# A change to a kernel

A Trainium2 kernel in raw Bass. Each change is traced through the code before it is run; then its result is given, and at the end why.

## The inputs

From the reference program:

~~~python
D_MODEL = 1024
BATCH = 1
SEQ = 512
DEPTH = 2
HEAD_DIM = 64
A_HEADS = 8
A_WIDTH = A_HEADS * HEAD_DIM
DILATED_PATTERNS = ((128, 1), (512, 4), (2048, 16))
DIL_BLOCK = 128
DIFF_HEADS = 4
DIFF_QK_WIDTH = 2 * DIFF_HEADS * HEAD_DIM
DIFF_V_DIM = 2 * HEAD_DIM
DIFF_V_WIDTH = DIFF_HEADS * DIFF_V_DIM
Q_BLOCK = 128
ATT_IN_WIDTH = 3 * A_WIDTH + 2 * DIFF_QK_WIDTH + DIFF_V_WIDTH
ATT_MIX_WIDTH = A_WIDTH + DIFF_V_WIDTH
ROPE_THETA = 10000.0
HGRN_EXPAND = 128
HGRN_HEADS = D_MODEL // HGRN_EXPAND
HGRN_KEY_DIM = HGRN_EXPAND
HGRN_VAL_DIM = D_MODEL // HGRN_HEADS
HGRN_FORGET_WIDTH = HGRN_HEADS * HGRN_KEY_DIM
HGRN_VAL_WIDTH = HGRN_HEADS * HGRN_VAL_DIM
REC_IN_WIDTH = 2 * HGRN_FORGET_WIDTH + 2 * HGRN_VAL_WIDTH
REC_MIX_WIDTH = HGRN_VAL_WIDTH
HGRN_CHUNK = 64
FFN_HIDDEN = (8 * D_MODEL + 3 * 256 - 1) // (3 * 256) * 256
N_ATT_LAYERS = (DEPTH + 1) // 2
N_REC_LAYERS = DEPTH // 2
NORM_EPS = 1e-6
NEG_INF = -1e30
_drawn_inputs = setup_inputs
def setup_inputs(seed: int = 0) -> dict:
    key = jax.random.key(seed)
    ks = jax.random.split(key, 12)
    def dense(k, shape, fan_in):
        return jax.random.normal(k, shape, jnp.float32) * fan_in ** -0.5
    x = jax.random.normal(ks[0], (BATCH, SEQ, D_MODEL), jnp.float32)
    norm_gains = 1.0 + 0.05 * jax.random.normal(ks[1], (DEPTH, 4, D_MODEL), jnp.float32)
    att_w_in = dense(ks[2], (N_ATT_LAYERS, D_MODEL, ATT_IN_WIDTH), D_MODEL)
    att_lambda = 0.1 * jax.random.normal(ks[3], (N_ATT_LAYERS, 4, HEAD_DIM), jnp.float32)
    att_subln = 1.0 + 0.05 * jax.random.normal(ks[4], (N_ATT_LAYERS, DIFF_V_DIM), jnp.float32)
    att_w_out = dense(ks[5], (N_ATT_LAYERS, ATT_MIX_WIDTH, D_MODEL), ATT_MIX_WIDTH)
    rec_w_in = dense(ks[6], (N_REC_LAYERS, D_MODEL, REC_IN_WIDTH), D_MODEL)
    rec_lower_bounds = 0.5 * jax.random.normal(ks[7], (N_REC_LAYERS, HGRN_FORGET_WIDTH), jnp.float32)
    rec_gnorm = 1.0 + 0.05 * jax.random.normal(ks[8], (N_REC_LAYERS, HGRN_VAL_DIM), jnp.float32)
    rec_w_out = dense(ks[9], (N_REC_LAYERS, REC_MIX_WIDTH, D_MODEL), REC_MIX_WIDTH)
    ffn_w_in = dense(ks[10], (DEPTH, D_MODEL, 2 * FFN_HIDDEN), D_MODEL)
    ffn_w_out = dense(ks[11], (DEPTH, FFN_HIDDEN, D_MODEL), FFN_HIDDEN)
    return {'x': x, 'norm_gains': norm_gains, 'att_w_in': att_w_in, 'att_lambda': att_lambda,
            'att_subln': att_subln, 'att_w_out': att_w_out, 'rec_w_in': rec_w_in,
            'rec_lower_bounds': rec_lower_bounds, 'rec_gnorm': rec_gnorm, 'rec_w_out': rec_w_out,
            'ffn_w_in': ffn_w_in, 'ffn_w_out': ffn_w_out}
def setup_inputs(seed=0):
    import zlib
    import numpy as np
    out = dict(_drawn_inputs(seed))
    spreads = {}
    factors = {'att_lambda': 6.858}
    for name, (base, spread) in spreads.items():
        noise = np.random.default_rng([zlib.crc32(name.encode()), seed]).standard_normal(out[name].shape)
        drawn = base * np.exp(spread * noise) if base else spread * noise
        out[name] = jnp.asarray(drawn.astype(out[name].dtype))
    for name, factor in factors.items():
        out[name] = (out[name] * factor).astype(out[name].dtype)
    return out
~~~

## The kernel

This version passes the check below. Parts that the changes do not touch are left out, as marked.

~~~python
from contextlib import ExitStack
import numpy as np
import concourse.bass as bass
from concourse import mybir
P = 128
F32 = mybir.dt.float32
F32R = mybir.dt.float32r
U8 = mybir.dt.uint8
ALU = mybir.AluOpType
ACT = mybir.ActivationFunctionType
AXX = mybir.AxisListType.X
D = 1024
T = 512
KT = D // P
TT = T // P
HD = 64
SCALE = HD ** -0.5
FFN = 2816
FT = FFN // P
UC = 256
EPS = 1e-6
LAMBDA_INIT = 0.8 - 0.6 * float(np.exp(-0.3 * 0.0))
BIG = 1e30
CH = 128
LEVELS = (64, 32, 16, 8, 4, 2, 1)
NL = len(LEVELS)
EXP_LN = "natural_log_exp_and_others"
ATT_IN = 0
ATT_OUT = ATT_IN + 12
FFN_IN = (ATT_OUT + 4, ATT_OUT + 4 + 22 + 12 + 16 + 4)
FFN_OUT = (FFN_IN[0] + 22, FFN_IN[1] + 22)
REC_IN = FFN_OUT[0] + 12
REC_OUT = REC_IN + 16
UNITS = FFN_OUT[1] + 12
C_GAIN, C_SUB, C_GN, C_LB, C_ALL = 0, 64, 65, 66, 74
class Steps:
    def __init__(self, sem, names):
        self.sem, self.names, self.k = sem, names, 0
        self.at = {n: k + 1 for k, n in enumerate(names)}
        assert len(self.at) == len(names)
    def wait(self, eng, name, i=0):
        eng.wait_ge(self.sem, i * len(self.names) + self.at[name])
    def done(self, ins, name):
        assert self.names[self.k % len(self.names)] == name, (name, self.names[self.k % len(self.names)])
        self.k += 1
        ins.then_inc(self.sem, 1)
def trunk(nc, x, norm_gains, att_w_in, att_lambda, att_subln, att_w_out, rec_w_in,
          rec_lower_bounds, rec_gnorm, rec_w_out, ffn_w_in, ffn_w_out,
          cos_t, sin_t, mask_a, mask_b, ident_in, level_masks, out):
    with ExitStack() as ctx:
        def sb(name, shape, dt=F32):
            return ctx.enter_context(nc.sbuf_tensor(name, shape, dt))
        def sem(name):
            return ctx.enter_context(nc.semaphore(name))
        def phase(*items):
            with ExitStack() as e:
                return [e.enter_context(nc.sbuf_tensor(n, s, d)) for n, s, d in items]
        bank = [ctx.enter_context(nc.psum_tensor(f"bank{i}", [P, T], F32)) for i in range(8)]
# ... lines 59 to 152 left out
        def weight_rows(w, k0, nk, col):
            return w.rearrange("(k p) n -> p k n", p=P)[:, k0:k0 + nk, bass.ds(col, UC)]
        def load(sp, pair, slot, src):
            if not (isinstance(pair, int) and pair == 0):
                sp.wait_ge(w_lo, pair * 2 + (slot - 1))
            nk = src.shape[1]
            sp.dma_start(raw[:, slot, 0:nk, :], src).then_inc(raw_in[slot], 16)
        def of_unit(w, slot, halves, part):
            if not halves:
                v = w[:, slot, :, :]
                return v if part is None else v[:, 4 * part:4 * part + 4, :]
            v = w[:, slot, :, :].rearrange("p k n -> p (k n)")
            if w is raw:
                v = v.rearrange("p (kh a x) -> p a kh x", a=2, x=HD // 2)
            else:
                v = v.rearrange("p (a kh x) -> p a kh x", a=2, x=HD // 2)
            n = v.shape[2] // 2
            return v if part is None else v[:, :, n * part:n * part + n, :]
        def split_hi(act, pair, slot, halves=False, part=None):
            if isinstance(pair, int) and pair * 2 + slot >= UNITS:
                return
            if not (isinstance(pair, int) and pair == 0):
                act.wait_ge(unit_done, pair * 2 + (slot - 1))
            act.wait_ge(raw_in[slot], pair * 16 + 16)
            a = nc.scalar.activation(of_unit(whi, slot, halves, part), of_unit(raw, slot, halves, part), ACT.Copy)
            if part != 0:
                a.then_inc(w_hi, 1)
        def split_lo(dve, pair, slot, halves=False, part=None):
            if isinstance(pair, int) and pair * 2 + slot >= UNITS:
                return
            dve.wait_ge(w_hi, pair * 2 + slot + 1)
            v = nc.vector.tensor_tensor(of_unit(wlo, slot, halves, part), of_unit(raw, slot, halves, part),
                                        fview(of_unit(whi, slot, halves, part)), ALU.subtract)
            if part != 0:
                v.then_inc(w_lo, 1)
# ... lines 188 to 225 left out
        def gain(row, c):
            return cols[:, C_GAIN + row * KT + c:C_GAIN + row * KT + c + 1]
        def tile_act(act, b, c):
            act.wait_ge(x_new, KT * b + c + 1)
            nc.scalar.activation(act_hi[:, c, :], xres[:, c, :], ACT.Copy, scale=gain(2 * b, c)).then_inc(x_hi, 1)
            if c >= 3:
                act.wait_ge(x_acc, 7 * b + c - 2)
            dst = xsq[:, :] if c == 0 else sq_ring[:, c % 2, :]
            nc.scalar.activation(dst, xres[:, c, :], ACT.Square).then_inc(x_sq, 1)
        def tile_lo(dve, b, c):
            dve.wait_ge(x_hi, KT * b + c + 1)
            nc.vector.scalar_tensor_tensor(out=act_lo[:, c, :], in0=xres[:, c, :], scalar=gain(2 * b, c),
                                           in1=fview(act_hi[:, c, :]), op0=ALU.mult,
                                           op1=ALU.subtract).then_inc(x_lo, 1)
        def squares_pool(pool, b):
            for c in range(1, KT):
                pool.wait_ge(x_sq, KT * b + c + 1)
                if c > 1:
                    pool.wait_ge(x_acc, 7 * b + c - 1)
                nc.gpsimd.tensor_tensor(xsq[:, :], xsq[:, :], sq_ring[:, c % 2, :], ALU.add).then_inc(x_acc, 1)
        def stat_pe(pe, b):
            pe.wait_ge(x_acc, 7 * (b + 1))
            nc.tensor.matmul(bank[4][:, :], ones[:, :], xsq[:, :], start=True, stop=True)
            for t in range(TT):
                mm = nc.tensor.matmul(bank[5][:, t:t + 1], xsq[:, t * P:(t + 1) * P], ones[:, 0:1],
                                      start=True, stop=True)
            mm.then_inc(stat_mm, 1)
        def stat_act(act, b):
            act.wait_ge(stat_mm, b + 1)
            nc.scalar.activation(ln_tmp[:, :], bank[4][:, :], ACT.Ln, scale=1.0 / D, bias=eps_col[:, :])
            nc.scalar.activation(lnT_tmp[:, :], bank[5][:, 0:TT], ACT.Ln, scale=1.0 / D,
                                 bias=eps_col[:, :]).then_inc(stat_ln, 1)
            act.wait_ge(stat_ln, b + 1)
            nc.scalar.activation(rB[:, :], ln_tmp[:, :], ACT.Exp, scale=-0.5)
            nc.scalar.activation(rT[:, :], lnT_tmp[:, :], ACT.Exp, scale=-0.5).then_inc(r_ready, 1)
        def mixer_evac_act(act, b, mix, unit, tile, banks):
            act.wait_ge(unit_done, unit + 1)
            for m in range(2):
                if not (isinstance(tile, int) and tile == 0):
                    act.wait_ge(m_acc, tile + (9 * (b - 1) + m))
                nc.scalar.activation(mix[:, bass.ds(tile + m, 1), :].rearrange("p a t -> p (a t)"),
                                     bank[banks + m][:, :], ACT.Copy)
                nc.scalar.activation(sq_ring[:, m, :], bank[banks + m][:, :], ACT.Square).then_inc(m_evac, 1)
        def mixer_zero_dve(dve, b):
            if b > 1:
                dve.wait_ge(m_mm, b - 1)
            nc.vector.memset(msq[:, :], 0.0).then_inc(m_acc, 1)
        def mixer_sum_dve(dve, b, tile):
            for m in range(2):
                dve.wait_ge(m_evac, tile + (KT * (b - 1) + m + 1))
                dve.wait_ge(m_acc, tile + (9 * (b - 1) + m + 1))
                nc.vector.tensor_tensor(msq[:, :], msq[:, :], sq_ring[:, m, :], ALU.add).then_inc(m_acc, 1)
        def post_pe(pe, b):
            pe.wait_ge(m_acc, 9 * b)
            nc.tensor.matmul(bank[4][:, :], ones[:, :], msq[:, :], start=True, stop=True).then_inc(m_mm, 1)
        def post_act(act, b):
            act.wait_ge(m_mm, b)
            nc.scalar.activation(ln_tmp[:, :], bank[4][:, :], ACT.Ln, scale=1.0 / D,
                                 bias=eps_col[:, :]).then_inc(m_ln, 1)
            act.wait_ge(m_ln, b)
            nc.scalar.activation(rM[:, :], ln_tmp[:, :], ACT.Exp, scale=-0.5).then_inc(rM_ready, 1)
            if b < 4:
                for c in range(KT):
                    tile_act(act, b, c)
        def post_dve(dve, b, mix):
            dve.wait_ge(rM_ready, b)
            for c in range(KT + 2):
                if c < KT:
                    nc.vector.scalar_tensor_tensor(out=mix[:, c, :], in0=mix[:, c, :], scalar=gain(2 * b - 1, c),
                                                   in1=rM[:, :], op0=ALU.mult, op1=ALU.mult).then_inc(m_scaled, 1)
                if 1 <= c <= KT:
                    dve.wait_ge(m_scaled, KT * (b - 1) + c)
                    nc.vector.tensor_tensor(xres[:, c - 1, :], xres[:, c - 1, :], mix[:, c - 1, :],
                                            ALU.add).then_inc(x_new, 1)
                if c >= 2 and b < 4:
                    tile_lo(dve, b, c - 2)
        block = ctx.enter_context(nc.Block())
        @block.sync
        def _(sp):
            for t in range(TT):
                sp.dma_start(x_in[:, t, :], x[0, t * P:(t + 1) * P, :]).then_inc(x_in_sem[t], 16)
            w = att_w_in[0]
            def stage(h, slot, into):
                r, q = h % 4, h % 2
                for half in range(2):
                    d = HD * q + 32 * half
                    sp.dma_start(qk_st[d:d + 32, slot, :, :],
                                 rope[32 * r:32 * r + 32, h // 4, :, half, :]).then_inc(into, 16)
            def att_load(u):
                if u < 12:
                    col = (0, 512, 256, 768, 1024, 1280, 1536, 2048, 2560, 1792, 2304, 2816)[u]
                    load(sp, u // 2, u % 2, weight_rows(w, 0, KT, col))
                else:
                    load(sp, u // 2, u % 2, weight_rows(att_w_out[0], 0, KT, (u - ATT_OUT) * UC))
            def stage(h, slot, into):
                row, q = h % 4, h % 2
                for half in range(2):
                    d = HD * q + 32 * half
                    sp.dma_start(qk_st[d:d + 32, slot, :, :],
                                 rope[32 * row:32 * row + 32, h // 4, :, half, :]).then_inc(into, 16)
            def stage_a(h):
                if h == 4:
                    sp.wait_ge(rope_out, 8)
                sp.wait_ge(sc_done, 4 * (h - 1))
                stage(h, 0, qk_in[h % 2])
            def stage_b(d):
                if d == 0:
                    sp.wait_ge(rope_out, 12)
                elif d == 1:
                    sp.wait_ge(sc_done, 32)
                elif d == 2:
                    sp.wait_ge(rope_out, 16)
                if d >= 2:
                    sp.wait_ge(sc_done, 32 + 8 * (d - 1))
                for q in range(2):
                    stage(8 + 2 * d + q, (d + 1) % 2, qd_in[(d + 1) % 2])
            for u in range(6):
                att_load(u)
            sp.wait_ge(rope_out, 4)
            stage(0, 0, qk_in[0])
            stage(1, 0, qk_in[1])
            for u in (6, 7, 8):
                att_load(u)
            stage_a(2)
            att_load(9)
            stage_a(3)
            stage_a(4)
            att_load(10)
            stage_a(5)
            stage_a(6)
            att_load(11)
            stage_a(7)
            stage_b(0)
            att_load(12)
            stage_b(1)
            att_load(13)
            stage_b(2)
            stage_b(3)
            att_load(14)
            att_load(15)
            for layer in range(2):
                w1, w2 = ffn_w_in[layer], ffn_w_out[layer]
                with sp.Fori(0, FFN // UC) as i:
                    load(sp, i + FFN_IN[layer] // 2, 0, weight_rows(w1, 0, KT, i * UC))
                    load(sp, i + FFN_IN[layer] // 2, 1, weight_rows(w1, 0, KT, i * UC + FFN))
                with sp.Fori(0, 2) as i:
                    for v in range(6):
                        m, kc = divmod(v, 3)
                        load(sp, i * 3 + (FFN_OUT[layer] // 2 + v // 2), v % 2,
                             weight_rows(w2, 8 * kc, min(8, FT - 8 * kc), i * (2 * UC) + m * UC))
                if layer == 0:
                    w = rec_w_in[0]
                    with sp.Fori(0, 2) as i:
                        for s in range(2):
                            load(sp, i + REC_IN // 2, s, weight_rows(w, 0, KT, i * (2 * UC) + (2 * D + s * UC)))
                    sp.wait_ge(m_mm, 2)
                    sp.dma_start(qb_sb[:, :, :].rearrange("p a t -> p (a t)")[:, 0:NL * P], level_masks).then_inc(rmask_in, 16)
                    with sp.Fori(0, 4) as i:
                        for s in range(2):
                            load(sp, i + (REC_IN // 2 + 2), s, weight_rows(w, 0, KT, i * UC + s * D))
                    with sp.Fori(0, 2) as i:
                        for s in range(2):
                            load(sp, i + (REC_IN // 2 + 6), s, weight_rows(w, 0, KT, i * (2 * UC) + (3 * D + s * UC)))
                    with sp.Fori(0, 2) as i:
                        for s in range(2):
                            load(sp, i + REC_OUT // 2, s, weight_rows(rec_w_out[0], 0, KT, i * (2 * UC) + s * UC))
            for half in range(2):
                sp.wait_ge(y_copied, 4 * half + 4)
                cs = slice(half * T, half * T + T)
                sp.dma_start(out[0].rearrange("(a p) d -> p a d", p=P)[:, :, cs], y_out[:, :, cs]).then_inc(y_out_sem, 16)
            sp.wait_ge(y_out_sem, 32)
        H_STEPS_T = ["keT0", "keT1", "diag0", "diag1"] + [f"lev{l}_{a}" for l in range(NL) for a in range(2)] \
            + ["u0", "u1", "o0", "o1"]
        H_STEPS_S = ["diag0", "diag1"] + [f"lev{l}_{a}" for l in range(NL) for a in range(2)]
        EV = ["qgate", "forget", "key", "scan", "dke", "d0", "qb", "ke", "d1", "mq0", "d2", "mq1", "d3",
              "mq2", "mq3", "d4", "d5", "mq4", "d6", "mq5", "mq6"]
        EA = ["qe", "ql", "qs", "fe", "fl", "fs", "g", "eb", "ebl", "eke"] \
            + [f"{x}{l}" for l in range(NL) for x in ("et", "es")]
        ev, ea = Steps(hg_v, EV), Steps(hg_a, EA)
        ep = Steps(hg_p, [f"mk{l}" for l in range(NL)])
        ht, hs = Steps(hg_t, H_STEPS_T), Steps(hg_s, H_STEPS_S)
        hk = Steps(hg_k, ["keT0", "keT1", "ocopy0", "osq0", "ocopy1", "osq1"])
        ho = Steps(hg_o, [f"s{c}_{a}" for a in range(2) for c in range(1, 4)] + ["ss0", "ss1"])
        qf = REC_IN // 2 + 2
        bw = Steps(bw_done, ["rinv", "ratio", "w"])
        bn = Steps(bn_v, ["s2", "ss", "ss_eps", "o"])
        bna = Steps(bn_a, ["sq", "ln", "r"])
        FV = ["g0", "g1", "u0", "h0", "u1", "h1", "lo0", "lo1"]
        FA = ["s0", "s1", "hi0", "hi1"]
        fvs = [Steps(v, FV) for v in ffn_v]
        fas = [Steps(v, FA) for v in ffn_a]
        A_ITEMS, ITEMS = 32, 48
        def scores_of_step(m):
            if m + 3 < A_ITEMS:
                return [m + 3]
            b = m + 2 - A_ITEMS
            return [A_ITEMS + 2 * b, A_ITEMS + 2 * b + 1] if 0 <= b < 16 else []
        def score(n):
            if n < A_ITEMS:
                return n // 4, n // 4 % 2, n % 4, 2 + n // 4 % 2
            d, q = divmod(n - A_ITEMS, 8)
            return d, q % 2, q // 2, 2 * (d % 2) + q % 2
        UNIT_K = ((0, 1), (2, 3), (4,), (5, 6), (7,), ())
        def unit_of_step(m):
            return (6 + m // 6, UNIT_K[m % 6]) if m < 30 else (11, UNIT_K[m - 32]) if 32 <= m < 38 else (None, ())
        def evac_of_step(m):
            return 6 + m // 6 if m in (5, 11, 17, 23, 29) else 11 if m == 37 else None
        ROPE_UNITS = {0: (0, 0), 1: (0, 1), 2: (1, 0), 3: (1, 1), 6: (2, 0), 7: (2, 1), 9: (3, 0), 10: (3, 1)}
        ROPE_AT = {u: n for n, u in enumerate(ROPE_UNITS)}
        V_UNITS = (4, 5, 8, 11)
        HI_AT = {0: 7, 5: 8, 11: 9, 17: 10, 23: 11, 29: 12, 37: 13}
        def split_of_step(m, lag):
            for half in range(2):
                if m - lag - half in HI_AT:
                    return HI_AT[m - lag - half], half
            return None
        OUT_AT = {38: 0, 39: 1, 40: 2, 41: 3, 42: 4, 44: 5, 47: 6}
        OUT_BANK = (6, 7, 6, 7, 3, 3, 3, 3)
        def copied(eng, m):
            if m >= A_ITEMS:
                eng.wait_ge(pT_act, 24 + m - A_ITEMS + 1)
            elif m % 4 == 3:
                eng.wait_ge(pT_dve, m // 4 + 1)
            else:
                eng.wait_ge(pT_act, 3 * (m // 4) + m % 4 + 1)
        @block.tensor
        def _(pe):
            mm = nc.tensor.matmul
            tr = nc.tensor.transpose
            pe.wait_ge(ident_in_sem, 16)
            pe.wait_ge(small_in, 16 * 5)
            tr(bank[7][:, 0:C_ALL], colsrc[0:C_ALL, :], ident[0:C_ALL, 0:C_ALL]).then_inc(colsT, 1)
            for c in range(KT):
                if c >= 4:
                    pe.wait_ge(x_new, c - 3)
                for t in range(TT):
                    if c == 0:
                        pe.wait_ge(x_in_sem[t], 16)
                    last = tr(bank[c % 4][:, t * P:(t + 1) * P], x_in[:, t, c * P:(c + 1) * P], ident[:, :])
                last.then_inc(xT_done, 1)
            pe.wait_ge(setup, 1)
            pe.wait_ge(lam_v, 3)
            mm(bank[6][:, 0:1], ones[0:1, :], lam_s[0:1, 4:5], start=True, stop=True).then_inc(lam_t, 1)
            for u in range(4):
                unit_features(pe, u // 2, u % 2, KT, act_hi, act_lo, 2 * (u % 2), rope_cols=True,
                              ready=(x_lo, 0) if u == 0 else None,
                              free=(x_new, 8) if u < 2 else (qk_evac, u - 1))
                if u == 0:
                    stat_pe(pe, 0)
            def scores(n):
                head, sub, i, _ = score(n)
                if n < A_ITEMS:
                    slot = 0
                    if i == 0:
                        pe.wait_ge(qk_in[sub], 32 * (head // 2 + 1))
                else:
                    slot = (head + 1) % 2
                    if i == 0 and sub == 0:
                        pe.wait_ge(qd_in[slot], 64 * (head // 2 + 1))
                if n >= 3:
                    pe.wait_ge(neg_done, n - 2)
                h = slice(HD * sub, HD * sub + HD)
                mm(bank[n % 3][:, 0:(i + 1) * P], qk_st[h, slot, 0, i * P:(i + 1) * P],
                   qk_st[h, slot, 1, 0:(i + 1) * P], start=True, stop=True).then_inc(sc_done, 1)
            def transposes(m):
                if m < A_ITEMS:
                    pe.wait_ge(p_done, m + 1)
                    slot = m % 4
                else:
                    bw.wait(pe, "w", m - A_ITEMS)
                    slot = 2 * (m % 2)
                if m:
                    copied(pe, m - 1)
                if m - 1 in OUT_AT and OUT_AT[m - 1] >= 4:
                    pe.wait_ge(oa_lo, OUT_AT[m - 1] + 1)
                for k in range(m % 4 + 1):
                    last = tr(bank[3][:, k * P:(k + 1) * P], prob[:, slot, k * P:(k + 1) * P], ident[:, :])
                last.then_inc(pT_done, 1)
            def values(m):
                copied(pe, m)
                h, i = divmod(m, 4)
                if m < A_ITEMS:
                    width, col = HD, h * HD
                    if i == 0 and h >= 2:
                        pe.wait_ge(o_done, h - 1)
                else:
                    d = h - 8
                    width, col = P, 512 + d * P
                    if i == 0 and d < 2:
                        pe.wait_ge(o_done, 7 + d)
                    elif i == 0:
                        bn.wait(pe, "o", d - 2)
                    if m == A_ITEMS + 8:
                        pe.wait_ge(v_evac, 4)
                for k in range(i + 1):
                    last = mm(bank[4 + h % 2][:, i * width:(i + 1) * width], probT[:, m % 2, k * P:(k + 1) * P],
                              vtok[:, k, col:col + width], start=k == 0, stop=k == i)
                last.then_inc(pv_done, 1)
            def output_tile(c):
                if c < 4:
                    src = oA[c]
                    if c == 0:
                        pe.wait_ge(v_evac, 4)
                    pe.wait_ge(o_done, 2 * c + 2)
                else:
                    src = oB
                    bn.wait(pe, "o", c - 4)
                    copied(pe, ITEMS - 1 if c == 7 else {4: 42, 5: 44, 6: 47}[c])
                if c >= 2:
                    pe.wait_ge(oa_lo, c - 1 if c < 4 else c)
                for i in range(TT):
                    last = tr(bank[OUT_BANK[c]][:, i * P:(i + 1) * P], src[:, i, :], ident[:, :])
                last.then_inc(oT_done, 1)
            for u in (4, 5):
                unit_tokens(pe, u // 2, u % 2, 4 + 2 * (u % 2), free=((r_ready, 1), (lam_v, 4))[u - 4])
                if u == 4:
                    pe.wait_ge(qk_evac, 4)
                    for n in range(3):
                        scores(n)
            pe.wait_ge(v_evac, 1)
            for m in range(ITEMS):
                unit, ks = unit_of_step(m)
                half = 0
                def projections(ks):
                    for k in ks:
                        free = None
                        if k == 0:
                            before = unit - 1
                            free = (qk_evac, ROPE_AT[before] + 1) if before in ROPE_AT else (v_evac, V_UNITS.index(before) + 1)
                        if unit in ROPE_AT:
                            unit_features(pe, unit // 2, unit % 2, 1, act_hi, act_lo, 6, k0=k, w0=k, first=k == 0,
                                          last=k == KT - 1, rope_cols=True, free=free, part=k < KT - 1)
                        else:
                            unit_tokens(pe, unit // 2, unit % 2, 6, free=free, ks=(k,))
                transposes(m)
                for n in scores_of_step(m):
                    scores(n)
                projections(ks[0:1])
                if m:
                    if m == 1:
                        pe.wait_ge(v_evac, 2)
                    values(m - 1)
                projections(ks[1:])
                if m in OUT_AT:
                    output_tile(OUT_AT[m])
                if m >= 42:
                    unit_features(pe, ATT_OUT // 2, 0, 1, act_hi, act_lo, 6, ready=(oa_lo, 0), k0=m - 42, w0=m - 42,
                                  first=m == 42, last=False, part=True, free=(oa_lo, 4))
            values(ITEMS - 1)
            def out_projection(base, ready, b):
                for u in range(4):
                    banks = 2 * (u % 2)
                    if base == ATT_OUT and u == 0:
                        for k in (6, 7):
                            if k == 7:
                                output_tile(7)
                            unit_features(pe, base // 2, 0, 1, act_hi, act_lo, 6, ready=ready, k0=k, w0=k,
                                          first=False, last=k == 7, part=k == 6)
                        continue
                    unit_features(pe, base // 2 + u // 2, u % 2, KT, act_hi, act_lo, banks,
                                  ready=ready if u == 0 else None,
                                  free=(m_evac, KT * (b - 1) + 2 * (u - 1)) if u >= 2 else None)
                post_pe(pe, b)
            def ffn(layer):
                b = 1 + 2 * layer
                fv = fvs[layer]
                def pair(i):
                    peeled = isinstance(i, int)
                    for s in range(2):
                        unit_features(pe, i + FFN_IN[layer] // 2, s, KT, act_hi, act_lo, 2 * s,
                                      ready=(x_lo, KT * b) if peeled and s == 0 else None,
                                      free=None if peeled else (fv.sem, i * len(fv.names) - (len(fv.names) - fv.at["g1" if s == 0 else "u1"])))
                        if peeled and s == 0:
                            stat_pe(pe, b)
# ... lines 600 to 624 left out
            def qf_pair(j):
                for s in range(2):
                    unit_features(pe, j + (REC_IN // 2 + 2), s, KT, act_hi, act_lo, 2 * s,
                                  free=(rv_evac, 3 + s) if isinstance(j, int) else (s_qf, j * 2 + (s - 1)))
# ... lines 629 to 667 left out
            def gates(u, free):
                unit_tokens(pe, REC_IN // 2 + 6 + u // 2, u % 2, 2 * (u % 2), free=free)
            def gated_transposes(u):
                pe.wait_ge(g_mul, 8 * (u + 1))
                for h in range(2):
                    if 2 * u + h >= 2:
                        pe.wait_ge(gT_lo, 2 * u + h - 1)
                    for t in range(TT):
                        last = tr(bank[4 + h][:, t * P:(t + 1) * P], og[:, u % 2, t, h * P:(h + 1) * P], ident[:, :])
                    last.then_inc(gT_done, 1)
# ... lines 678 to 713 left out
            def level_keys(j):
                for l, L in enumerate(LEVELS):
                    ea.wait(pool, f"es{l}", j)
                    if l >= 4:
                        ht.wait(pool, f"lev{l - 4}_1", j)
                    elif not isinstance(j, int):
                        ht.wait(pool, f"lev{l + 4 if l < 3 else 3}_1", j - 1)
                    v = lambda ap: ap.rearrange("p a t -> p (a t)").rearrange("p (b h t) -> p b h t", h=2, t=L)[:, :, 0, :]
                    ep.done(g.tensor_tensor(v(m_sb[:, l % 4]), v(e_sb[:, l % 2]), v(k_sb[:, :, :]), ALU.mult), f"mk{l}")
# ... lines 723 to 727 left out
        def _(act):
            A = nc.scalar.activation
# ... lines 730 to 749 left out
            def evac_qk(u, banks):
                n = ROPE_AT[u]
                act.wait_ge(unit_done, u + 1)
                if n:
                    act.wait_ge(rope_out, 2 * n)
                for h in range(2):
                    last = A(rtmp[:, h, :], bank[banks + h][:, :], ACT.Copy)
                last.then_inc(qk_evac, 1)
# ... lines 758 to 762 left out
            def tokens_evac(u, unit, dst, base, count, stat, banks, tiles=range(TT)):
                act.wait_ge(r_ready, stat + 1)
                act.wait_ge(unit_done, unit + 1)
                for t in tiles:
                    last = A(dst[:, t, base:base + UC], bank[banks + 2 * (u % 2) + t // 2][:, (t % 2) * UC:(t % 2 + 1) * UC],
                             ACT.Copy, scale=rT[:, t:t + 1])
                last.then_inc(count, 1)
            def exponential(n):
                _, _, i, row = score(n)
                act.wait_ge(neg_done, n + 1)
                if n >= 4:
                    act.wait_ge(pT_done, n - 3 if n < A_ITEMS + 4 else A_ITEMS + (n - A_ITEMS) // 2 - 1)
                A(prob[:, n % 4, 0:(i + 1) * P], negs[:, n % 4, 0:(i + 1) * P], ACT.Exp, scale=-1.0,
                  bias=nmax[:, row, i:i + 1], accum_out=rsum[:, row, i:i + 1]).then_inc(p_done, 1)
            def copy_pT(m):
                N = (m % 4 + 1) * P
                act.wait_ge(pT_done, m + 1)
                if m >= 2:
                    act.wait_ge(pv_done, m - 1)
                A(probT[:, m % 2, 0:N], bank[3][:, 0:N], ACT.Copy).then_inc(pT_act, 1)
            def output_hi(c):
                act.wait_ge(oT_done, c + 1)
                A(act_hi[:, c, :], bank[OUT_BANK[c]][:, :], ACT.Copy,
                  scale=1.0 if c < 4 else lam_s[:, 6:7]).then_inc(oa_hi, 1)
            def norm_squares(d):
                act.wait_ge(pv_done, A_ITEMS + 4 * (d + 1))
                bna.done(A(osq[:, :], bank[4 + d % 2][:, :], ACT.Square), "sq")
            def norm_root(d):
                bn.wait(act, "ss_eps", d)
                bna.done(A(oss[:, 1, :], oss[:, 0, :], ACT.Ln, scale=1.0 / P), "ln")
                bna.wait(act, "ln", d)
                bna.done(A(oss[:, 2, :], oss[:, 1, :], ACT.Exp, scale=-0.5), "r")
# ... lines 795 to 799 left out
            for m in range(ITEMS):
# ... lines 801 to 815 left out
                elif d >= 0 and phase_ == 1:
                    norm_root(d)
                if m in OUT_AT:
                    output_hi(OUT_AT[m])
            norm_squares(3)
            norm_root(3)
            output_hi(7)
            def out_projection(base, b, mix):
                for u in range(4):
                    if u == 2 or u == 0 and base != ATT_OUT:
                        split_hi(act, base // 2 + u // 2, 1)
                    mixer_evac_act(act, b, mix, base + u, 2 * u, 6 if base == ATT_OUT and u == 0 else 2 * (u % 2))
                    if u % 2 == 0:
                        split_hi(act, base // 2 + u // 2 + 1, 0)
                post_act(act, b)
# ... lines 831 to 851 left out
                def six_units(i):
                    for v in range(6):
                        m, kc = divmod(v, 3)
                        if v % 2 == 0:
                            split_hi(act, i * 3 + (base + v // 2), 1)
                        if kc == 2:
                            mixer_evac_act(act, b + 1, mix_ffn, i * 6 + (FFN_OUT[layer] + v), i * 4 + 2 * m, 2 * m)
                        if v % 2 == 0:
                            split_hi(act, i * 3 + (base + v // 2 + 1), 0)
# ... lines 861 to 882 left out
            def level_exps(j, ls):
                for l in ls:
                    ev.wait(act, f"d{l}", j)
                    for x, h, sgn in (("et", 1, 1.0), ("es", 0, -1.0)):
                        v = blocks(e_sb[:, l % 2], LEVELS[l])[:, :, h, :]
                        ea.done(A(v, v, ACT.Exp, scale=sgn), f"{x}{l}")
# ... lines 889 to 912 left out
                    v = bank[6 + a][:, :].rearrange("p (c t) -> p c t", c=TT)
                    hk.done(A(ro[:, :, bass.ds(j * UC + a * P, P)], v, ACT.Copy), f"ocopy{a}")
                    if a:
                        ho.wait(act, "ss0", j)
                    elif not isinstance(j, int):
                        pass
                    hk.done(A(r_sq[:, :], bank[6 + a][:, :], ACT.Square), f"osq{a}")
            split_hi(act, qf, 1)
            split_hi(act, qf + 1, 0)
            with act.Fori(1, 4) as j:
                split_hi(act, j + qf, 1)
                gates_and_decays(j - 1)
                split_hi(act, j + (qf + 1), 0)
                heads(j - 1)
            split_hi(act, qf + 4, 1)
            gates_and_decays(3)
            split_hi(act, qf + 5, 0)
            heads(3)
            ho.wait(act, "ss1", 3)
            A(r_rs[:, 1, :, :], r_rs[:, 0, :, :], ACT.Ln, scale=1.0 / P, bias=eps_col[:, :]).then_inc(rrs_a, 1)
            act.wait_ge(rrs_a, 1)
            A(r_rs[:, 2, :, :], r_rs[:, 1, :, :], ACT.Exp, scale=-0.5).then_inc(rrs_a, 1)
            def gate_silu(u):
                act.wait_ge(unit_done, REC_IN + 12 + u + 1)
                if u >= 2:
                    act.wait_ge(g_mul, 8 * (u - 1))
                for t in range(TT):
                    A(gate[:, u % 2, t, :], bank[2 * (u % 2) + t // 2][:, (t % 2) * UC:(t % 2 + 1) * UC],
                      ACT.Silu, scale=rT[:, t:t + 1]).then_inc(g_silu, 1)
            gate_silu(0)
            split_hi(act, qf + 5, 1)
            gate_silu(1)
            gate_silu(2)
            split_hi(act, qf + 6, 0)
            gate_silu(3)
            for c in range(KT):
                act.wait_ge(gT_done, c + 1)
                A(act_hi[:, c, :], bank[4 + c % 2][:, :], ACT.Copy, scale=cols[:, C_GN:C_GN + 1]).then_inc(gT_hi, 1)
            act.preload_act_table_set(EXP_LN)
            out_projection(REC_OUT, 3, mix_rec)
            ffn(1)
            for c in range(KT):
                act.wait_ge(yT_done, c + 1)
                b = (0, 1, 2, 3, 5, 6, 7, 4)[c]
                A(y_out[:, :, c * P:(c + 1) * P], bank[b][:, :].rearrange("p (a f) -> p a f", a=TT), ACT.Copy).then_inc(y_copied, 1)
        @block.vector
        def _(dve):
            V = nc.vector
            TTo, STT, TS = V.tensor_tensor, V.scalar_tensor_tensor, V.tensor_scalar
            turn = [0]
            def waited(dve):
                turn[0] += 1
                k = turn[0] % 8
                V.memset(pad[:, k:k + 1], 0.0)
            dve.wait_ge(small_in, 16 * 5)
            TTo(lam_in[0:1, 0, :], lam_in[0:1, 0, :], lam_in[0:1, 1, :], ALU.mult)
            TTo(lam_in[0:1, 2, :], lam_in[0:1, 2, :], lam_in[0:1, 3, :], ALU.mult).then_inc(lam_v, 1)
            dve.wait_ge(lam_v, 1)
            V.tensor_reduce(lam_s[0:1, 0:2], lam_in[0:1, :, :].rearrange("p (a b) d -> p a b d", b=2)[:, :, 0, :],
                            axis=AXX, op=ALU.add).then_inc(lam_v, 1)
            for c in range(KT + 1):
                if c < KT:
                    dve.wait_ge(xT_done, c + 1)
                    V.tensor_copy(xres[:, c, :], bank[c % 4][:, :]).then_inc(x_new, 1)
                if c >= 1:
                    tile_lo(dve, 0, c - 1)
                if c == 2:
                    split_lo(dve, 0, 0, True)
            dve.wait_ge(lam_a, 1)
            STT(out=lam_s[0:1, 4:5], in0=lam_s[0:1, 2:3], scalar=LAMBDA_INIT, in1=lam_s[0:1, 3:4],
                op0=ALU.add, op1=ALU.subtract).then_inc(lam_v, 1)
            dve.wait_ge(lam_t, 1)
            TS(lam_s[:, 5:6], bank[6][:, 0:1], -1.0, None, ALU.mult)
            dve.wait_ge(colsR, 1)
            TS(lam_s[:, 6:7], cols[:, C_SUB:C_SUB + 1], 1.0 - LAMBDA_INIT, None, ALU.mult).then_inc(lam_v, 1)
            split_lo(dve, 0, 1, True)
            dve.wait_ge(r_ready, 1)
            dve.wait_ge(rope_in, 32)
            TTo(cosr[:, :], cosr[:, :], rB[:, :], ALU.mult)
            TTo(sinr[:, :], sinr[:, :], rB[:, :], ALU.mult).then_inc(rope_tab, 1)
            dve.wait_ge(rope_tab, 1)
            def rotate(u, step):
                n = ROPE_AT[u]
                tab = (sinr, cosr)[step][:, :].unsqueeze(1).to_broadcast([P, 2, T])
                if step == 0:
                    dve.wait_ge(qk_evac, n + 1)
                else:
                    dve.wait_ge(rope_mul, 2 * n + 1)
                dst = rtmp[:, 2:4, :] if step == 0 else rtmp[:, 0:2, :]
                TTo(dst, rtmp[:, 0:2, :], tab, ALU.mult).then_inc(rope_mul, 1)
            for u in range(4):
                split_lo(dve, (u + 2) // 2, u % 2, u + 2 in ROPE_AT)
                rotate(u, 0)
                rotate(u, 1)
            def negated(n):
                _, _, i, row = score(n)
                N, msk = (i + 1) * P, mskA if n < A_ITEMS else mskB
                dve.wait_ge(sc_done, n + 1)
                if n >= 4:
                    dve.wait_ge(p_done, n - 3)
                waited(dve)
                V.tensor_tensor_reduce(out=negs[:, n % 4, 0:N], in0=bank[n % 3][:, 0:N], in1=msk[:, T - N:T],
                                       scale=-SCALE, scalar=3e38, op0=ALU.add, op1=ALU.min,
                                       accum_out=nmax[:, row, i:i + 1]).then_inc(neg_done, 1)
            def copy_pT(m):
                dve.wait_ge(pT_done, m + 1)
                dve.wait_ge(pv_done, m - 1)
                V.tensor_copy(probT[:, m % 2, :], bank[3][:, :]).then_inc(pT_dve, 1)
            def head_out(h):
                row = 2 + h % 2
                dve.wait_ge(p_done, 4 * (h + 1))
                V.reciprocal(rinv[:, row, :], rsum[:, row, :]).then_inc(rinv_done, 1)
                dve.wait_ge(rinv_done, h + 1)
                dve.wait_ge(pv_done, 4 * (h + 1))
                TTo(oA[h // 2][:, :, HD * (h % 2):HD * (h % 2 + 1)], by_block(bank[4 + h % 2][:, 0:TT * HD]),
                    rinv[:, row, :].unsqueeze(2).to_broadcast([P, TT, HD]), ALU.mult).then_inc(o_done, 1)
            def weights(b):
                d, i = divmod(b, 4)
                N, q = (i + 1) * P, 2 * (d % 2)
                s0, r1 = rsum[:, q, i:i + 1], rinv[:, q + 1, i:i + 1]
                p0, p1 = prob[:, 2 * (b % 2), 0:N], prob[:, 2 * (b % 2) + 1, 0:N]
                dve.wait_ge(p_done, A_ITEMS + 2 * b + 2)
                bw.done(V.reciprocal(r1, rsum[:, q + 1, i:i + 1]), "rinv")
                bw.wait(dve, "rinv", b)
                bw.done(STT(out=r1, in0=s0, scalar=lam_s[:, 5:6], in1=r1, op0=ALU.mult, op1=ALU.mult), "ratio")
                bw.wait(dve, "ratio", b)
                bw.done(STT(out=p0, in0=p1, scalar=r1, in1=p0, op0=ALU.mult, op1=ALU.add), "w")
            def norm_sum(d):
                bna.wait(dve, "sq", d)
                s0 = rsum[:, 2 * (d % 2), :]
                bn.done(TTo(oss[:, 2, :], s0, s0, ALU.mult), "s2")
                bn.done(V.tensor_reduce(oss[:, 0, :], by_block(osq[:, :]), axis=AXX, op=ALU.add), "ss")
                bn.wait(dve, "ss", d)
                bn.done(STT(out=oss[:, 0, :], in0=oss[:, 2, :], scalar=EPS * P, in1=oss[:, 0, :],
                            op0=ALU.mult, op1=ALU.add), "ss_eps")
            def norm_out(d):
                bna.wait(dve, "r", d)
                if d:
                    dve.wait_ge(oT_done, 4 + d)
                bn.done(TTo(oB, by_block(bank[4 + d % 2][:, :]),
                            oss[:, 2, :].unsqueeze(2).to_broadcast([P, TT, P]), ALU.mult), "o")
            def output_lo(c):
                dve.wait_ge(oa_hi, c + 1)
                STT(out=act_lo[:, c, :], in0=bank[OUT_BANK[c]][:, :], scalar=1.0 if c < 4 else lam_s[:, 6:7],
                    in1=fview(act_hi[:, c, :]), op0=ALU.mult, op1=ALU.subtract).then_inc(oa_lo, 1)
            dve.wait_ge(lam_v, 4)
            dve.wait_ge(masks_in, 32)
            split_lo(dve, 3, 0, True)
            for n in range(3):
                negated(n)
            for m in range(ITEMS):
                if m < A_ITEMS and m % 4 == 3:
                    copy_pT(m)
                if A_ITEMS - 1 <= m < ITEMS - 1:
                    weights(m + 1 - A_ITEMS)
                for n in scores_of_step(m):
                    negated(n)
                for step in range(2):
                    if evac_of_step(m - step) in ROPE_AT:
                        rotate(evac_of_step(m - step), step)
                if m <= A_ITEMS and m % 4 == 0 and m:
                    head_out(m // 4 - 1)
                if split_of_step(m, 2):
                    u, half = split_of_step(m, 2)
                    split_lo(dve, u // 2, u % 2, u in ROPE_AT, half)
                d, phase_ = divmod(m - A_ITEMS - 4, 4)
                if d >= 0 and phase_ == 0:
                    norm_sum(d)
                if m in OUT_AT:
                    output_lo(OUT_AT[m])
                if d >= 0 and phase_ == 2:
                    norm_out(d)
            norm_sum(3)
            norm_out(3)
            output_lo(7)
            def out_projection(base, b, mix):
                mixer_zero_dve(dve, b)
                for u in range(4):
                    if u % 2 == 0:
                        if u == 2 or base != ATT_OUT:
                            split_lo(dve, base // 2 + u // 2, 1)
                        split_lo(dve, base // 2 + u // 2 + 1, 0)
                    mixer_sum_dve(dve, b, 2 * u)
                post_dve(dve, b, mix)
            def ffn(layer):
                b = 1 + 2 * layer
                fv, fa = fvs[layer], fas[layer]
                base = FFN_IN[layer] // 2
                def pair(i):
                    split_lo(dve, i + base, 1)
                    if isinstance(i, int):
                        dve.wait_ge(r_ready, b + 1)
                    dve.wait_ge(unit_done, i * 2 + (FFN_IN[layer] + 1))
                    for m in range(2):
                        if not isinstance(i, int):
                            fv.wait(dve, f"lo{m}", i - 1)
                        fv.done(TTo(f_g[:, m, :], bank[m][:, :], rB[:, :], ALU.mult), f"g{m}")
                    split_lo(dve, i + (base + 1), 0)
                    dve.wait_ge(unit_done, i * 2 + (FFN_IN[layer] + 2))
                    for m in range(2):
                        if m:
                            fv.wait(dve, "h0", i)
                        elif not isinstance(i, int):
                            fv.wait(dve, "h1", i - 1)
                        fv.done(TTo(f_u[:, :], bank[2 + m][:, :], rB[:, :], ALU.mult), f"u{m}")
                        fv.wait(dve, f"u{m}", i)
                        fa.wait(dve, f"s{m}", i)
                        fv.done(TTo(f_g[:, m, :], f_g[:, m, :], f_u[:, :], ALU.mult), f"h{m}")
                    for m in range(2):
                        fa.wait(dve, f"hi{m}", i)
                        dst, hi = (t[:, bass.ds(i * 2 + m, 1), :].rearrange("p a t -> p (a t)") for t in (hid_lo, hid_hi))
                        fv.done(TTo(dst, f_g[:, m, :], fview(hi), ALU.subtract), f"lo{m}")
                pair(0)
                with dve.Fori(1, FFN // UC) as i:
                    pair(i)
                mixer_zero_dve(dve, b + 1)
                base = FFN_OUT[layer] // 2
                def six_units(i):
                    for v in range(6):
                        m, kc = divmod(v, 3)
                        if v % 2 == 0:
                            split_lo(dve, i * 3 + (base + v // 2), 1)
                        if kc == 2:
                            mixer_sum_dve(dve, b + 1, i * 4 + 2 * m)
                        if v % 2 == 0:
                            split_lo(dve, i * 3 + (base + v // 2 + 1), 0)
                if layer == 0:
                    with dve.Fori(0, 2) as i:
                        six_units(i)
                else:
                    six_units(0)
                    six_units(1)
                post_dve(dve, b + 1, mix_ffn)
            out_projection(ATT_OUT, 1, mix_att)
            ffn(0)
            lbc = cols[:, C_LB:C_LB + 8]
            TTo(lb[:, 0, :], lbc, lbc, ALU.subtract).then_inc(lb_v, 1)
            split_lo(dve, REC_IN // 2, 1)
            dve.wait_ge(lb_a, 1)
            V.reciprocal(lb[:, 2, :], lb[:, 1, :]).then_inc(lb_v, 1)
            dve.wait_ge(lb_v, 2)
            TTo(lb[:, 1, :], lb[:, 1, :], lb[:, 2, :], ALU.mult).then_inc(lb_v, 1)
            dve.wait_ge(lb_v, 3)
            TTo(lb[:, 3, :], lb[:, 1, :], lb[:, 1, :], ALU.subtract).then_inc(lb_v, 1)
            dve.wait_ge(lb_v, 4)
            TS(lb[:, 4, :], lb[:, 3, :], -1.0, 1.0, ALU.mult, ALU.add).then_inc(lb_v, 1)
            split_lo(dve, REC_IN // 2 + 1, 0)
            split_lo(dve, REC_IN // 2 + 1, 1)
            split_lo(dve, REC_IN // 2 + 2, 0)
            flat = lambda ap: ap.rearrange("p a t -> p (a t)")
            blocks = lambda ap, L: flat(ap).rearrange("p (b h t) -> p b h t", h=2, t=L)
            chunks = lambda ap: flat(ap).rearrange("p (c t) -> p c t", t=CH)
            def qf_evac(j):
                for s, dst in ((0, q_sb), (1, k_sb)):
                    dve.wait_ge(unit_done, j * 2 + (REC_IN + 4 + s + 1))
                    for a in range(2):
                        last = TTo(dst[:, a, :], bank[2 * s + a][:, :], rB[:, :], ALU.mult)
                    last.then_inc(s_qf, 1)
            def diff(j, l):
                L = LEVELS[l]
                if l >= 2:
                    ev.wait(dve, f"mq{l - 2}", j)
                    ep.wait(dve, f"mk{l - 2}", j)
                else:
                    ev.wait(dve, "scan", j)
                v = flat(b_sb[:, :, :]).rearrange("p (b t) -> p b t", t=2 * L)
                ev.done(TTo(flat(e_sb[:, l % 2]).rearrange("p (b t) -> p b t", t=2 * L), v,
                            v[:, :, L - 1:L].to_broadcast([P, 2 * T // (2 * L), 2 * L]), ALU.subtract), f"d{l}")
            def queries(j, l):
                ea.wait(dve, f"et{l}", j)
                if l >= 4:
                    ht.wait(dve, f"lev{l - 4}_1", j)
                v = lambda ap: blocks(ap, LEVELS[l])[:, :, 1, :]
                ev.done(TTo(v(m_sb[:, l % 4]), v(e_sb[:, l % 2]), v(q_sb[:, :, :]), ALU.mult), f"mq{l}")
            def gates_and_decays(j):
                ea.wait(dve, "qs", j)
                ev.done(STT(out=flat(q_sb[:, :, :]), in0=flat(q_sb[:, :, :]), scalar=float(P) ** -0.5,
                            in1=flat(e_sb[:, 0]), op0=ALU.mult, op1=ALU.mult), "qgate")
                ea.wait(dve, "fs", j)
                for a in range(2):
                    col = lambda r: lb[:, r, bass.ds(j * 2 + a, 1)]
                    last = TS(e_sb[:, 1, a, :], e_sb[:, 1, a, :], col(4), col(3), ALU.mult, ALU.add)
                ev.done(last, "forget")
                ev.wait(dve, "forget", j)
                ev.done(TS(flat(k_sb[:, :, :]), flat(e_sb[:, 1]), -1.0, 1.0, ALU.mult, ALU.add), "key")
                ea.wait(dve, "g", j)
                dve.wait_ge(setup, 3)
                ev.done(V.tensor_tensor_scan(flat(b_sb[:, :, :]), rzero[:, :], flat(e_sb[:, 1]), 0.0,
                                             ALU.mult, ALU.add), "scan")
                ev.wait(dve, "scan", j)
                ev.done(TTo(chunks(ke_sb[:, :, :]), chunks(b_sb[:, :, :]),
                            chunks(b_sb[:, :, :])[:, :, CH - 1:CH].to_broadcast([P, 2 * TT, CH]), ALU.subtract), "dke")
                diff(j, 0)
                ea.wait(dve, "eb", j)
                ev.done(TTo(flat(qb_sb[:, :, :]), flat(qb_sb[:, :, :]), flat(q_sb[:, :, :]), ALU.mult), "qb")
                ea.wait(dve, "eke", j)
                ev.done(TTo(flat(ke_sb[:, :, :]), flat(ke_sb[:, :, :]), flat(k_sb[:, :, :]), ALU.mult), "ke")
                diff(j, 1)
                queries(j, 0)
                diff(j, 2)
                queries(j, 1)
                diff(j, 3)
                queries(j, 2)
                queries(j, 3)
            def select(j, name, l, a):
                ht.wait(dve, name, j)
                v = lambda ap: ap.rearrange("p (c t) -> p c t", t=CH)
                if l is None:
                    hs.done(TTo(v(att[:, a, :]), v(bank[6 + a][:, :]),
                                ident[:, :].unsqueeze(1).to_broadcast([P, TT, P]), ALU.mult), name)
                else:
                    hs.wait(dve, f"diag{a}" if l == 0 else f"lev{l - 1}_{a}", j)
                    if not isinstance(j, int):
                        waited(dve)
                    hs.done(V.copy_predicated(v(att[:, a, :]), rmask[:, l, :].unsqueeze(1).to_broadcast([P, TT, P]),
                                              v(bank[6 + a][:, :])), name)
            def heads(j, then):
                lev = lambda l: [select(j, f"lev{l}_{a}", l, a) for a in range(2)]
                for a in range(2):
                    select(j, f"diag{a}", None, a)
                diff(j, 4)
                lev(0)
                diff(j, 5)
                queries(j, 4)
                lev(1)
                diff(j, 6)
                queries(j, 5)
                lev(2)
# ... lines 1241 to 1288 left out
            def gated_lo(c):
                dve.wait_ge(gT_hi, c + 1)
                STT(out=act_lo[:, c, :], in0=bank[4 + c % 2][:, :], scalar=cols[:, C_GN:C_GN + 1],
                    in1=fview(act_hi[:, c, :]), op0=ALU.mult, op1=ALU.subtract).then_inc(gT_lo, 1)
# ... lines 1293 to 1304 left out
def constants():
# ... lines 1306 to 1308 left out
    cos, sin = (np.tile(f(ang).astype(np.float32), (P // half, 1)) for f in (np.cos, np.sin))
# ... lines 1310 to 1318 left out
_INS = ["x", "norm_gains", "att_w_in", "att_lambda", "att_subln", "att_w_out", "rec_w_in",
        "rec_lower_bounds", "rec_gnorm", "rec_w_out", "ffn_w_in", "ffn_w_out"]
def kernel(**inputs):
# ... lines 1322 to 1326 left out
    for name, a in given.items():
        arrays[f"in_{name}"] = a
        args.append(nc.dram_tensor(f"in_{name}", a.shape, mybir.dt.from_np(a.dtype), kind="ExternalInput").ap())
    args.append(nc.dram_tensor("out_0", (1, T, D), F32, kind="ExternalOutput").ap())
# ... lines 1331 to 1333 left out
~~~

## The check

Each version is built for the chip and then run in the instruction-level simulator with its race detector on. The run must end, and the outputs must be finite and agree with the reference within bounds. A version can fail by a data race, a semaphore race, a deadlock, NaN or inf, wrong values, a read of memory that it has not written, or a refusal by the build. The simulator fills memory that was never written with NaN and refuses most reads of bytes that still belong to an earlier tile. The race detector takes semaphore waits and drains, with what follows from them, as order. Queue order serves between TensorE's matmuls and transposes, except in the row-tile case below; on another engine it does not order a compute instruction's write after an earlier compute instruction's read, whatever the distance. It also counts as data races, when nothing orders them, two engines on one PSUM bank and 32-partition quadrant, reads included; two matmuls from different row tiles of one tiling mode into one bank and quadrant; and two Pool instructions in which different Q7 cores both read or both write the same 16 partitions, the cores being counted from each operand's start partition. A wait on an engine's compute instruction covers its earlier compute instructions. Most reads of SBUF or PSUM bytes last written under another tensor's name are refused, padding included.

## Change 1, to the kernel above

~~~diff
--- before.py
+++ after.py
@@ -433,7 +433,7 @@
         ROPE_UNITS = {0: (0, 0), 1: (0, 1), 2: (1, 0), 3: (1, 1), 6: (2, 0), 7: (2, 1), 9: (3, 0), 10: (3, 1)}
         ROPE_AT = {u: n for n, u in enumerate(ROPE_UNITS)}
         V_UNITS = (4, 5, 8, 11)
-        HI_AT = {0: 7, 5: 8, 11: 9, 17: 10, 23: 11, 29: 12, 37: 13}
+        HI_AT = {0: 7, 5: 8, 11: 9, 17: 10, 23: 11, 33: 12, 44: 13}
         def split_of_step(m, lag):
             for half in range(2):
                 if m - lag - half in HI_AT:
@@ -1065,6 +1065,8 @@
                     copy_pT(m)
                 if A_ITEMS - 1 <= m < ITEMS - 1:
                     weights(m + 1 - A_ITEMS)
+                if m - 1 in OUT_AT:
+                    output_lo(OUT_AT[m - 1])
                 for n in scores_of_step(m):
                     negated(n)
                 for step in range(2):
@@ -1078,10 +1080,9 @@
                 d, phase_ = divmod(m - A_ITEMS - 4, 4)
                 if d >= 0 and phase_ == 0:
                     norm_sum(d)
-                if m in OUT_AT:
-                    output_lo(OUT_AT[m])
                 if d >= 0 and phase_ == 2:
                     norm_out(d)
+            output_lo(6)
             norm_sum(3)
             norm_out(3)
             output_lo(7)
~~~

### Trace

1. Hunks.
   - Hunk 1 moves `HI_AT` keys: unit 12 from 29 to 33, unit 13 from 37 to 44. This touches `whi`, `wlo`, `raw` slots 0 and 1, `w_hi`, `w_lo`, and `raw_in`.
   - Hunk 2 adds `output_lo(OUT_AT[m - 1])` after `weights` and before `negated`. This touches banks 6, 7, 3, `act_lo`, `oa_lo`.
   - Hunk 3 removes the same-step `output_lo`, and adds `output_lo(6)` after the loop.

2. Does each half still fall inside the 48 steps? On Vector, `split_of_step(m, 2)` gives unit 12 at m=35,36 and unit 13 at m=46,47. Both halves fit. The Scalar call is in left-out lines, so its lag is unseen; lags of 0 to 2 fit. Keys 23, 33, 44 do not collide, and units remain in ascending order, so `w_hi` and `w_lo` still count by unit.

3. Can unit 12 overwrite weights in use? `split_hi` waits `unit_done` >= 6*2-1 = 11. Unit 10 uses slot 0, and its last projection is at PE step 28. Unit 13 waits `unit_done` >= 12; unit 11 has its last k at step 36. `split_lo` waits `w_hi` >= 13 or 14, which follows those waits. Both overwrites are ordered.

4. Do the loads stall? `att_load(13)` needs `w_lo` >= 12, unaffected. `stage_b(2)` and `stage_b(3)` are queued before `att_load(14)`, which needs `w_lo` >= 13, reached at Vector step 36. `att_load(15)` needs 14, reached at step 47. No attention input is queued behind either load. Unit 12's first use is `if m >= 42`, after its split at 36; unit 13's is in `out_projection`, after the loop. The wait lines of `unit_features` are left out.

5. New order of `output_lo`: c=0 at step 39, 1 at 40, 2 at 41, 3 at 42, 4 at 43, 5 at 45, 6 after the loop, then 7. Each c occurs once and ascending, so `oa_lo` value c+1 still names tile c.

6. PE waits against this order. `output_tile(2)` at PE 40 wants `oa_lo` 1 (Vector 39); `output_tile(3)` at 41 wants 2 (Vector 40). `output_tile(4)` at 42 wants 4, from Vector 42, where the new line precedes `norm_out(1)`. That matters because `norm_out(1)` waits `oT_done` >= 5, raised by this very tile. The call is ahead of that wait, so no cycle forms. `output_tile(5)` at 44 wants 5 (Vector 43), `output_tile(6)` at 47 wants 6 (Vector 45), and `output_tile(7)` wants 7 from the call after the loop.

7. Can `transposes(43)` deadlock? It waits `oa_lo` >= 5, now behind `weights(12)` on Vector. `weights(12)` waits `p_done` >= 58, so exponential(57). Its score is issued in PE step 42, its `negated` in Vector step 42, and its probability slot needs `pT_done` >= 43, given by `transposes(42)`. Nothing printed requires PE 43. The Scalar loop placement is left out, so only the printed dependencies can be closed. `transposes(45)` is alike: `weights(14)` needs exponential(61), score in PE 44 and `pT_done` >= 45, all ahead of it.

8. Does the earlier place inside a step starve `negated`? At Vector 43, `output_lo(4)` waits `oa_hi` 5, whose tile is PE 42. Scores 56 and 57 in PE 42 need `neg_done` 54 and 55, supplied by Vector 40 and 41. At Vector 42, `output_lo(3)` depends on PE 41. Vector thus waits only on earlier PE steps there.

9. Bank conflicts. Tile 4 lies in bank 3; `transposes(43)` rewrites it after `oa_lo` >= 5, and the Scalar copy follows that transpose. Tile 5 is guarded by `oa_lo` >= 6. Tile 6 in bank 3 has no further transpose; `output_tile(7)` waits 7. Banks 6 and 7 are reused by tiles 2 and 3 after `oa_lo` 1 and 2, and by the projection after `free=(oa_lo, 4)`. Scalar's read of each tile precedes Vector's by `oa_hi`. The Trainium skill's page on PSUM counts concurrent read pairs as collisions, and these waits separate them.

10. The tail. Projection chunk k=5 at step 47 needs `act_lo` 5, written at Vector 45; k=6 follows `output_lo(6)`. `norm_sum(3)` waits for Scalar's square after `values(47)`. PE step 47 needs `oa_lo` 6 only, so `output_lo(6)` after the loop does not hold up `values(47)`. `norm_out(3)` waits `oT_done` >= 7, already signalled by tile 6. Instructions and operands are unchanged, and no space grows.

11. Forecast: a pass. The riskiest access is the later read of bank 3 by `output_lo(4)`, closed by `pe.wait_ge(oa_lo, OUT_AT[m - 1] + 1)`. The remaining doubt is the unseen Scalar loop order.

Verdict before the run: it passes the check (chance of passing: 88 in 100).

### Result

The version passed the check.

## Why change 1 passed

A near version deadlocked:

~~~text
DeadlockException: Deadlock detected!
simulate(): machine quiescent with 34 timeline(s) still parked — deadlock:
  Core 0: PE waits for DVE, DVE waits for PE.
  The program has branches, so an instruction said to be still to come may never run.
  Core 0: PE is stuck at I-1834 (Matmult, ke
~~~

From that version to this one:

~~~diff
--- before.py
+++ after.py
@@ -1066,4 +1066,6 @@
                 if A_ITEMS - 1 <= m < ITEMS - 1:
                     weights(m + 1 - A_ITEMS)
+                if m - 1 in OUT_AT:
+                    output_lo(OUT_AT[m - 1])
                 for n in scores_of_step(m):
                     negated(n)
@@ -1079,6 +1081,4 @@
                 if d >= 0 and phase_ == 0:
                     norm_sum(d)
-                if m - 1 in OUT_AT:
-                    output_lo(OUT_AT[m - 1])
                 if d >= 0 and phase_ == 2:
                     norm_out(d)
~~~

The riskiest spot is Vector step 43. At PE step 43, `transposes(43)` waits `pe.wait_ge(oa_lo, OUT_AT[m - 1] + 1)`, which is `oa_lo` >= 5, before `scores_of_step(43)` issues scores 58 and 59. `output_lo(4)` raises that value. In this version it stands after `weights(12)` and before `negated(58)`, so it needs only tile 4 and `oa_hi` 5, both owed to PE step 42. `weights(12)` needs `p_done` >= 58, hence score 57 of PE step 42 and `pT_done` >= 43 from `transposes(42)`.

The near version put the same call after the `negated` loop. `negated(58)` waits `sc_done` >= 59, given by PE step 43 after `transposes(43)`, which waits for `output_lo(4)`, queued behind `negated(58)`. The message "PE waits for DVE, DVE waits for PE" fits this. It is cut off before naming the pair, so that the stuck Matmult is the transpose is likely only.

The deciding rule comes from the code: a queue is issued in order, so a signal must not stand behind a wait that needs it. The skill pages call the Vector queue strict FIFO.

On a chip. No chip run of this version is shown, and a pass in the simulator leaves that open.

The trace in hindsight. The forecast was right. Step 7 decided it: it placed `output_lo(4)` behind `weights(12)` and showed that this needs only PE step 42. Step 8 covered the place before `negated` but never stated that `negated(58)` behind PE step 43 would close a cycle, which is what the near version met. Steps 2, 4 and 7 rested partly on left-out lines (the Scalar loop and `unit_features`). The pass settles in the simulator the doubt about Scalar order.

To carry over. When a release signal is moved later within a pipelined step, list each wait that now precedes it on its engine and check that none needs work the other engine issues only after waiting for that signal.
